# A change to a kernel

A Trainium2 kernel in raw Bass. Each change is traced through the code before it is run; then its result is given, and at the end why.

## The inputs

From the reference program:

~~~python
D_MODEL = 1024
BATCH = 1
SEQ = 512
DEPTH = 1
CHUNK = 64
HEAD_DIM = 64
D_RWKV = 512
D_ATT = 512
D_MIX = D_RWKV + D_ATT
N_RWKV_HEADS = D_RWKV // HEAD_DIM
N_ATT_HEADS = D_ATT // HEAD_DIM
LORA_W = 64
LORA_A = 64
N_LEFT_CHUNKS = 8
BAND = (N_LEFT_CHUNKS + 1) * CHUNK
REL_CLIP = 128
N_REL = CHUNK + REL_CLIP
RMS_EPS = 1e-6
GN_EPS = 64e-5
D_SHIFT = 4 * D_RWKV + LORA_W + LORA_A
D_IN = D_SHIFT + 4 * D_ATT
D_MIX_2 = D_MODEL
SSD_WIDTH = D_MIX_2 // 2
SSD_HEAD_DIM = 64
SSD_HEADS = SSD_WIDTH // SSD_HEAD_DIM
SSD_GROUPS = 2
SSD_STATE = 128
SSD_CONV = 4
SSD_CHUNK = 128
ATTN_WIDTH = D_MIX_2 // 4
ATTN_HEAD_DIM = 64
ATTN_HEADS = ATTN_WIDTH // ATTN_HEAD_DIM
ATTN_BLOCK = 128
CONV_WIDTH = D_MIX_2 - SSD_WIDTH - ATTN_WIDTH
CONV_KERNEL = 31
XBC_WIDTH = SSD_WIDTH + 2 * SSD_GROUPS * SSD_STATE
D_IN_2 = SSD_WIDTH + XBC_WIDTH + SSD_HEADS + 3 * ATTN_WIDTH + ATTN_HEADS + 2 * CONV_WIDTH
N_EXPERT_GROUPS = 4
EXPERTS_PER_GROUP = 8
TOP_K = 2
D_EXPERT = 512
def setup_inputs(seed=0):
    out = dict(first_inputs(seed))
    for name, value in second_inputs(seed + 1).items():
        if name != "x":
            out[name + "_2"] = value
    return out
def setup_inputs(seed=0):
    import zlib
    import numpy as np
    out = dict(_drawn_inputs(seed))
    spreads = {}
    factors = {'b_ada': 3.905,
     'w2': 4.417,
     'k_k': 8.0,
     'k_a': 5.31,
     'lnx_g': 4.336,
     'lnx_b': 8.0,
     'q_norm_g': 8.0,
     'k_norm_g': 8.0,
     'rel_bias': 5.151,
     'norm_mix_g_2': 6.496,
     'ssd_conv_b_2': 7.637,
     'ssd_d_2': 200.0,
     'ssd_norm_g_2': 7.919,
     'fox_f_bias_2': 3.531,
     'fox_norm_g_2': 8.0,
     'cm_conv_b_2': 8.0,
     'cm_ln_g_2': 8.0,
     'cm_ln_b_2': 8.0,
     'norm_ffn_g_2': 5.35,
     'b_router_group_2': 8.0,
     'b_router_expert_2': 8.0,
     'final_norm_g_2': 22.637}
    for name, (base, spread) in spreads.items():
        noise = np.random.default_rng([zlib.crc32(name.encode()), seed]).standard_normal(out[name].shape)
        drawn = base * np.exp(spread * noise) if base else spread * noise
        out[name] = jnp.asarray(drawn.astype(out[name].dtype))
    for name, factor in factors.items():
        out[name] = (out[name] * factor).astype(out[name].dtype)
    return out
~~~

## The kernel

This version passes the check below. Parts that the changes do not touch are left out, as marked.

~~~python
import concourse.bass as bass
from concourse import mybir
from contextlib import ExitStack
P = 128
SEQ, DM = 512, 1024
TT = SEQ // P
KD = DM // P
HD = 64
PAIRS = 4
D_RWKV = 512
N_REL = 192
REL_CLIP, REL_BACK = 128, 63
LEVELS = 7
CONV_K, SSD_K = 31, 4
NE, FE = 32, 512
MT = 64
NOV = 16
# ... lines 18 to 30 left out
def pack_columns(inputs):
    import numpy as np
    out = np.zeros((P, NCOLS), np.float32)
    for name, w in COLS:
        at = COL_AT[name]
# ... lines 36 to 42 left out
        elif name in ("q_norm_g", "k_norm_g"):
            out[:, at] = np.tile(a.reshape(HD), 2)
# ... lines 45 to 60 left out
def build_program(nc, A):
    fp32, i32, u32 = mybir.dt.float32, mybir.dt.int32, mybir.dt.uint32
    ALU, ACT, AX = mybir.AluOpType, mybir.ActivationFunctionType, mybir.AxisListType
    MUL, ADD, SUB, MAX, MIN = ALU.mult, ALU.add, ALU.subtract, ALU.max, ALU.min
    V, S, G, T = nc.vector, nc.scalar, nc.gpsimd, nc.tensor
    ctx = ExitStack()
    with ctx:
        def sb(name, shape, dt=fp32):
            return ctx.enter_context(nc.sbuf_tensor(name, shape, dt))
        def sem(name):
            return ctx.enter_context(nc.semaphore(name))
        X = sb("X", [P, TT, DM])
        hT = sb("hT", [P, KD, SEQ])
        yT = sb("yT", [P, KD, SEQ])
        cols = sb("cols", [P, NCOLS])
        ident = sb("ident", [P, P])
# ... lines 77 to 80 left out
        arena = sb("arena", [P, 36864])
# ... lines 82 to 104 left out
        banks = [ctx.enter_context(nc.psum_tensor(f"bank{i}", [P, 512], fp32)) for i in range(8)]
# ... lines 106 to 307 left out
            def done(self, ins):
                self.n += 1
                ins.then_inc(self.sem, 1)
                self.eng.wait_ge(self.sem, self.n)
# ... lines 312 to 407 left out
        ERL = 127 + 512
        COPIES = 16
        er_dram = nc.dram_tensor("bias_scratch", [8, COPIES, ERL], fp32, kind="Internal").ap()
# ... lines 411 to 477 left out
        CH = lambda c: slice(c * P, (c + 1) * P)
        def sp_block1(sp):
# ... lines 480 to 483 left out
            def load_ada(count):
                for _ in range(count):
                    n = ada_sent[0]
                    g, k = ada_loads[n]
                    w, at, m, _ = ada_groups[g]
# ... lines 489 to 515 left out
        def pool_block1(eng):
            def bias_load(g):
                w, at, m, _ = ada_groups[g]
# ... lines 519 to 521 left out
                src = bass.AP(b.tensor, at * 512, [[512, m], [1, 512]])
                eng.dma_start(ada_bias[0:32 * m:32, :], src).then_inc(s_adaw, 16)
# ... lines 524 to 564 left out
            def mod_io(g):
                w, at, m, _ = ada_groups[g]
# ... lines 567 to 573 left out
            def mod_cols(i, at):
                eng.dma_start(modc[i], mod_dram[at:at + DM].rearrange("(p k) -> p k", k=KD)).then_inc(s_modld, 16)
# ... lines 576 to 599 left out
            for b in range(step):
                src = bass.AP(er_dram.tensor, 127 - b, [[ERL - step, COPIES], [COPIES * ERL, 8], [1, 512]])
                eng.dma_start(bias[b::step, :, :], src).then_inc(s_biasld, 16)
            eng.wait_ge(s_pair, PAIRS)
            eng.dma_start(gateB, bass.AP(mod_dram.tensor, 2 * DM, [[0, P], [1, DM]])).then_inc(s_gateB, 16)
# ... lines 605 to 637 left out
        def dve_xn_tile(i, t):
            V.wait_ge(s_sq_rows, NORM0 + TT * (i - 1) + t + 1)
            if i == 2 and t >= 2:
                V.wait_ge(filled, fill_at[("hT", 2, t - 2, 1)] + 1)
# ... lines 642 to 700 left out
        def pe_ada(g, k):
            w, at, m, c0 = ada_groups[g]
# ... lines 703 to 705 left out
            slot, turn = ada_slot(n)
            T.wait_ge(ada_sem[slot], 16 * (turn + 1))
# ... lines 708 to 711 left out
        def pe_proj(name, rows=P, wait_hT=False):
            bank = fill(name)
            w = chunk_ready(name)
            for k in range(KD):
                if wait_hT:
                    wait_emptied(T, ("hT", 0, k))
# ... lines 718 to 756 left out
        def pe_block1(eng):
# ... lines 758 to 798 left out
            for p in range(PAIRS):
# ... lines 800 to 900 left out
                for c in range(TT):
# ... lines 902 to 910 left out
                    if c + 1 < TT:
# ... lines 912 to 917 left out
                        wait_emptied(eng, ("U", p, c))
# ... lines 919 to 921 left out
                wait_emptied(eng, ("U", p, TT - 1))
# ... lines 923 to 1008 left out
            def values_and_dt(t):
                for half in range(2):
                    wait_emptied(eng, ("hT", 1, t, half))
# ... lines 1012 to 1239 left out
        def dve_ada(g):
            w, at, m, _ = ada_groups[g]
# ... lines 1242 to 1247 left out
        def dve_block1(eng):
# ... lines 1249 to 1261 left out
            dve.done(V.tensor_copy(modc01.rearrange("p (v k) -> p v k", v=2),
                                   banks[ADA_BANK][:, 0:2 * KD].rearrange("p (k v) -> p v k", v=2)))
# ... lines 1264 to 1454 left out
            def out_rows(p, t):
                name = ("O", p, t)
                bank = take(V, name)
                empty(V, "dve", V.tensor_tensor(yT[:, 4 + p, CH(t)], bank[:, 0:P], aegs[:, p % 2, CH(t)], MUL), name)
# ... lines 1459 to 1512 left out
        side = sb("side", [P, 2176])
        mask16 = sb("mask16", [P, 2 * P], mybir.dt.bfloat16)
# ... lines 1515 to 1533 left out
        assert m1.at <= 12352
# ... lines 1535 to 1550 left out
        gate2, out_tmp = arena[:, 8192:8192 + DM], arena[:, 9216:9216 + 512]
        assert m2.at <= RING_AT, m2.at
# ... lines 1553 to 1579 left out
        def pool_block2(eng):
            done = pool.done
            done(G.iota(iota, pattern=[[1, 64]], base=0, channel_multiplier=0, allow_small_or_imprecise_dtypes=True))
            G.memset(half_row[0:MT, :], -4.0)
            done(G.memset(half_row[MT:P, :], -3.0))
            done(G.iota(thr, pattern=[[MT, STEPS]], base=MT, channel_multiplier=0, allow_small_or_imprecise_dtypes=True))
# ... lines 1586 to 1589 left out
            done(G.tensor_copy(ident16, ident[:, :]))
# ... lines 1591 to 1596 left out
            done(G.affine_select(out=sgn12, in_=sgn12, compare_op=ALU.is_gt, fill=-1.0,
# ... lines 1598 to 1605 left out
            def spread(dst, h):
                return eng.dma_start(dst, bass.AP(ac_dram.tensor, h * SEQ, [[0, P], [SEQ, 4], [1, SEQ]]))
# ... lines 1608 to 1611 left out
            eng.dma_start(wrb, bass.AP(A["b_router"].tensor, 0, [[0, P], [1, 36]])).then_inc(s_gate2, 16)
            eng.wait_ge(s_m1free, 1)
            eng.dma_start(gate2, bass.AP(mod_dram.tensor, 5 * DM, [[0, P], [1, DM]])).then_inc(s_gate2, 16)
            for t in range(TT):
                eng.wait_ge(s_xn, NORM0 + TT + t + 1)
                eng.dma_start(xn_dram[CH(t), :], xn_tiles[1][t]).then_inc(s_xnst, 16)
                eng.wait_ge(s_xnst, 16 * (t + 1))
            eng.wait_ge(filled, fill_at[("hT", 2, TT - 1, 1)] + 1)
            eng.sem_inc(s_slots, 1)
# ... lines 1621 to 1627 left out
        def act_block2(eng):
            def copy_out(name, dst, src=None, **kw):
                bank = take(S, name)
                empty(S, "act", S.activation(dst, bank[:, :] if src is None else src(bank), kw.pop("func", ACT.Copy), **kw), name)
# ... lines 1632 to 1688 left out
            def out_rows(i):
                g, t = STEPS_F[i]
                copy_out(("fO", i), fo[:, g, CH(t)], lambda bank: bank[:, 0:P])
# ... lines 1692 to 1775 left out
        def pe_block2(eng):
            for i in range(2):
                pe_proj(("glu_a", i))
                if not i:
                    wait_emptied(eng, ("fvd", TT - 1))
                    bank = fill(("dtf",))
                    for t in range(TT):
                        last = T.matmul(bank[0:12, CH(t)], dt_rows[:, t, :], ident[:, :], start=True, stop=True)
# ... lines 1784 to 1790 left out
            for c in range(TT):
                for a, src in ((0, L12), (1, AC12)):
                    last = T.transpose(bank[:, (2 * c + a) * 12:(2 * c + a + 1) * 12], src[:, CH(c)], ident[0:12, 0:12])
# ... lines 1794 to 1796 left out
            def scores(i):
# ... lines 1798 to 1800 left out
                for h in range(2):
                    r = slice(64 * h, 64 * h + 64)
                    T.matmul(two[h][:, 0:n], fq[r, g, CH(t)], fk[r, g, 0:n], start=True, stop=False)
                for h in range(2):
                    full(T.matmul(two[h][:, CH(t)], ident16, causal16, start=False, stop=True))
            def turn_probs(i):
                t = STEPS_F[i][1]
                for h in range(2):
                    eng.wait_ge(s_fprob, 2 * i + h + 1)
                    bank = fill(("fPT", i, h))
                    for j in range(t + 1):
                        last = T.transpose(bank[:, CH(j)], fsc[:, 2 * (i % 2) + h, CH(j)], ident[:, :])
                    full(last)
            def out_rows(i):
# ... lines 1815 to 1818 left out
                for j in range(t + 1):
                    for h in range(2):
                        last = T.matmul(bank[64 * h:64 * h + 64, 0:P], fv[:, j, (2 * g + h) * HD:(2 * g + h + 1) * HD],
                                        fpt[:, 2 * (i % 2) + h, CH(j)], start=j == 0, stop=j == t)
# ... lines 1823 to 1833 left out
            for n in range(TT):
                bank = fill(("xtok", n))
                for i in range(4):
                    last = T.transpose(bank[:, CH(i)], xc[:, i, CH(n)], ident[:, :])
# ... lines 1838 to 1840 left out
            for n in range(2):
                bank = fill(("cb", n))
                for c in range(TT):
                    last = T.matmul(bank[:, CH(c)], xc[:, 4 + n, CH(c)], xc[:, 6 + n, CH(c)], start=True, stop=True)
                full(last)
            for n in range(2):
                bank = fill(("btok", n))
                for u in range(2):
                    for g in range(2):
                        last = T.transpose(bank[:, CH(2 * u + g)], xc[:, 4 + g, CH(2 * n + u)], ident[:, :])
                full(last)
            def both(name, src):
                bank = fill(name)
                T.matmul(bank[:, :], ones, src[0], start=True, stop=False)
                full(T.matmul(bank[:, :], ones, src[1], start=False, stop=True))
# ... lines 1856 to 1866 left out
            def ssd_rows(i):
# ... lines 1868 to 1870 left out
                for c in range(TT):
                    for u in range(2):
                        hh = 2 * i + u
                        d, cm = ssd_tiles(hh)
                        o = bank[64 * u:64 * u + 64, CH(c)]
                        last = T.matmul(o, xdt[:, c, hh * HD:(hh + 1) * HD], d[:, CH(c)], start=True, stop=c == 0)
                        if c:
                            last = T.matmul(o, prev[:, c - 1, hh * HD:(hh + 1) * HD], cm[:, CH(c)], start=False, stop=True)
# ... lines 1879 to 1893 left out
            lg_bank = banks[bank_of[fill_at[("logits",)]]]
            old, by = fills[bank_before[fill_at[("logits",)]]]
            def logits(t):
                for half in range(2):
                    wait_emptied(eng, ("hT", 2, t, half))
                if not t:
                    eng.wait_ge(emptied[by], given[by][old])
                for k in range(KD):
                    last = T.matmul(lg_bank[:, 36 * t:36 * t + 36], hT[:, k, CH(t)], wr[:, k, :], start=k == 0, stop=k == KD - 1)
                if t == TT - 1:
                    full(last)
            def first_tile():
# ... lines 1906 to 1912 left out
                for half in range(2):
                    pe_out_part(1, 0, half, two[half], (0, 1), False, False)
                eng.wait_ge(s_y2, 2)
                for half in range(2):
# ... lines 1917 to 1922 stand in the diff
            for j in range(1, TT):
                T.matmul(bank[:, j * NE:TT * NE], ones, chosen[:, 0:TT - j, :].rearrange("p t n -> p (t n)"),
                         start=False, stop=j == TT - 1)
            eng.wait_ge(s_chosen, 2)
# ... lines 1927 to 1929 left out
            for n in range(2 * TT):
                last = T.matmul(bank[0:MT, 0:NE + NOV], hot_pos[:, n, :], hot_tile[:, n, :], start=n == 0, stop=n == 2 * TT - 1)
# ... lines 1932 to 1934 left out
            for q in range(2):
                for n in range(2 * TT):
                    last = T.matmul(bank[MT * q:MT * q + MT, 0:NE + NOV], hot_pos[:, n, :], hot_tile[:, n, :], start=n == 0, stop=n == 2 * TT - 1)
            full(last)
        s_y2, s_chosen, s_hot = sem("y2_made"), sem("experts_chosen"), sem("slots_hot")
        def dve_block2(eng):
# ... lines 1941 to 2003 left out
            def decay_logs(h):
                d, sums = ssd_tiles(h)
                for c in range(TT):
                    last = V.tensor_scalar(d[:, CH(c)], sums[:, CH(c)], tk[:, c, 1, h:h + 1], 0.0, SUB, MIN)
# ... lines 2008 to 2120 left out
            eng.sem_inc(s_slots, 2)
# ... lines 2122 to 2141 left out
        iotas = sb("iotas", [P, 68])
# ... lines 2143 to 2154 left out
        r_lg = rt(TT, 36)
        r_ohg, r_eg = rt(TT, 4), rt(TT, 4)
        r_el, r_el2, r_oh1, r_oh2, r_cand = (rt(TT, 8) for _ in range(5))
        r_m, r_m1, r_pg, r_d, r_w1 = (rt(TT) for _ in range(5))
        chosen = rt(TT, NE)
# ... lines 2160 to 2170 stand in the diff
        r_nov, r_incl, r_xs = rt(NE), rt(NE), rt(NE)
        r_t = rt(KT, NE)
        r_qs = rt(KT, STEPS)
        r_rk, r_xk, r_ek, r_q, r_pos, r_tile = (rt(KT) for _ in range(6))
        r_mig, r_mi1, r_mi2 = rt(TT), rt(TT), rt(TT)
        r_v = rt(NE + NOV)
        r_ones = ones[:, 0:NE]
# ... lines 2178 to 2184 stand in the diff
        xn_dram = nc.dram_tensor("xn_scratch", [SEQ, DM], fp32, kind="Internal").ap()
        def bc(a, n):
            return a.rearrange("p (t o) -> p t o", o=1).to_broadcast([P, TT, n])
        def bt(a, n):
            return a.rearrange("p (o n) -> p o n", o=1).to_broadcast([P, TT, n])
        def dve_router(eng):
# ... lines 2191 to 2237 left out
            empty(V, "dve", V.tensor_tensor(r_over, per_row(bank[:, 4 * NE:5 * NE], STEPS), to_rows(thr, NE, STEPS), ALU.is_gt), ("rank",))
            done(V.reduce_sum(r_nov, r_over, AX.X))
            done(V.tensor_tensor_scan(r_incl, r_ones, r_nov, 0.0, MUL, ADD))
            done(V.tensor_tensor(r_xs, r_incl, r_nov, SUB))
# ... lines 2242 to 2245 left out
            done(V.scalar_tensor_tensor(r_pos, r_q, -float(MT), r_rk, MUL, ADD))
            done(V.tensor_tensor(r_xk, r_xk, r_q, ADD))
            done(V.scalar_tensor_tensor(r_xk, r_xk, float(NE - 1), r_ek, ADD, SUB))
            done(V.tensor_scalar(r_q, r_q, 0.0, None, ALU.is_gt))
            done(V.tensor_tensor(r_xk, r_xk, r_q, MUL))
            done(V.tensor_tensor(r_tile, r_xk, r_ek, ADD))
            done(V.tensor_tensor(hot_pos, to_rows(iota, KT, MT), per_row(r_pos, MT), ALU.is_equal))
            V.tensor_tensor(hot_tile, to_rows(iota[:, 0:NE + NOV], KT, NE + NOV), per_row(r_tile, NE + NOV), ALU.is_equal)
            done(V.tensor_tensor(hot_pos.rearrange("p (k t) m -> p k t m", k=2), hot_pos.rearrange("p (k t) m -> p k t m", k=2),
                                 tok1.rearrange("p (a t b) -> p a t b", a=1, b=1).to_broadcast([P, 2, TT, MT]), MUL))
# ... lines 2256 to 2261 stand in the diff
            empty(V, "dve", V.scalar_tensor_tensor(v, bank[0:MT, 0:NE + NOV], -1.0, v, ADD, ADD), ("slots",))
            done(V.tensor_copy(slots[:, 0:NE + NOV], v))
            eng.sem_inc(s_routed, 1)
            second = hot_pos[:, TT:KT, :]
            done(V.tensor_scalar(r_half, second, 0.0, 0.5, ALU.is_gt, MUL))
            done(V.tensor_tensor(second, second, r_half, ADD))
            eng.sem_inc(s_hot, 1)
            bank = take(V, ("places",))
            done(V.tensor_scalar(r_place, bank[:, 0:NE + NOV], 0.0, 8192.0, ALU.is_equal, MUL))
            empty(V, "dve", V.scalar_tensor_tensor(r_place, bank[:, 0:NE + NOV], 4.0, r_place, MUL, ADD), ("places",))
            done(V.tensor_scalar(places, r_place, half_row, None, ADD))
            eng.sem_inc(s_routed, 1)
            done(V.tensor_tensor(r_q, hot_tile[:, :, NE - 1], wts.rearrange("p k t -> p (k t)"), MUL))
            done(V.scalar_tensor_tensor(hot_pos, hot_pos, 0.0, per_row(r_q, MT), ALU.is_gt, MUL))
            done(V.tensor_tensor(last_hot, hot_pos[:, 0:TT, :], hot_pos[:, TT:KT, :], ADD))
# ... lines 2277 to 2283 stand in the diff
        hflat = hT[:, :, :].rearrange("p k t -> p (k t)")
        class Tile:
            def __init__(self, u, xg, xT, hid, hidT, yo):
                self.xg, self.xT = xg, xT.rearrange("p (k m) -> p k m", m=MT)
                self.hid, self.hidT = hid, hidT.rearrange("p (j h m) -> p j h m", h=2, m=MT)
                self.yo = yo
                self.gathered, self.xf, self.stored = (sem(f"{n}_{u}") for n in (
                    "rows_gathered", "x_turned", "rows_stored"))
        class Steps:
            def __init__(self, which):
                (self.xT, self.gate_up, self.exp, self.hid, self.turned, self.hidT, self.down, self.rows,
# ... lines 2295 to 2297 left out
        first, more_ = Steps("first"), Steps("extra")
        tiles = [Tile(u, yflat[0:MT, 1024 * u:1024 * u + 1024], hflat[:, 512 * u:512 * u + 512],
                      hflat[:, 1536 + 256 * u:1792 + 256 * u], yflat[:, 3072 + 256 * u:3328 + 256 * u],
                      hflat[:, 2304 + 512 * u:2816 + 512 * u]) for u in range(U)]
        extra = Tile("extra", side[0:MT, 0:1024], side[:, 1024:1536], side[:, 1536:1792], side[:, 1792:2048],
                     cactB[:, :, :].rearrange("p k m -> p (k m)"))
        w_gu = [[sem(f"gate_up_loaded_{u}_{half}") for half in range(2)] for u in range(U)]
        w_dn = [sem(f"down_loaded_{u}") for u in range(U)]
        s_slots = sem("slots_first_free")
# ... lines 2307 to 2310 left out
        s_picked = [sem("first_indices_picked"), sem("extra_indices_picked")]
        s_placed_col = [sem("first_places_picked"), sem("extra_places_picked")]
        s_extra_kept = sem("extra_rows_kept")
        place_col = sb("place_col", [P, U + 2], u32)
        idx_col = sb("idx_col", [MT, U + 1], u32)
        def stand_alone(eng):
# ... lines 2317 to 2326 stand in the diff
                body(ROUNDS, u, ROUNDS * U + u)
        def before(it, u):
            return (it, u - 1) if u else (it - 1, U - 1)
        def after(it, u):
            return (it, u + 1) if u + 1 < U else (it + 1, 0)
        LAST = before(ROUNDS, REST) if REST else (ROUNDS - 1, U - 1)
        def extras(eng, e, body):
            lo = eng.value_load(ov_first[0:1, bass.ds(e, 1)], min_val=0, max_val=NOV)
            hi = eng.value_load(ov_first[0:1, bass.ds(e + 1, 1)], min_val=0, max_val=NOV)
            with eng.If(lo < hi):
# ... lines 2337 to 2346 stand in the diff
                                  .rearrange("o p a k n -> (o p) a k n")).then_inc(w_gu[u][half], 16)
# ... lines 2348 to 2363 stand in the diff
                    load_down(u, e)
                last_but_one = isinstance(e, int) and e == NE - 2
                if last_but_one:
                    next_down()
                if not (isinstance(e, int) and e == NE - 1):
# ... lines 2369 to 2381 stand in the diff
            eng.wait_ge(extra.stored, 16)
            for u in (1, 2, 0):
                eng.wait_ge(tiles[u].stored, 16 * (ROUNDS + (u < REST - 1)))
            for t in range(TT):
                eng.dma_start(yg[:, 2 * t:2 * t + 2, :], y_dram[2 * P * t:2 * P * t + 2 * P, :]
                              .rearrange("(p k) n -> p k n", k=2)).then_inc(s_fin[t], 16)
            for t in range(TT):
                eng.wait_ge(s_rows, t + 1)
                eng.dma_start(A["out"][CH(t), :], yg[:, 2 * t, :]).then_inc(s_out, 16)
            eng.wait_ge(s_out, 16 * TT)
        def pool_experts(eng):
# ... lines 2393 to 2395 left out
            done(G.memset(yflat[0:MT, 0:3072], 0.0))
            done(G.memset(slots[:, NE + NOV:NE + NOV + 1], 4 * SEQ))
            eng.wait_ge(s_routed, 1)
            def gather(tile, i, e, picked, n):
                G.tensor_copy(idx_col[:, i:i + 1], slots[:, bass.ds(e, 1)]).then_inc(picked, 1)
                eng.wait_ge(picked, n + 1)
                stand_alone(eng)
                eng.indirect_dma_start(tile.xg, None, xn_dram, bass.IndirectOffsetOnAxis(ap=idx_col[:, i:i + 1], axis=0),
                                       bounds_check=SEQ - 1, oob_is_err=False).then_inc(tile.gathered, 16)
            def scatter(tile, steps, i, e, picked, n):
                eng.wait_ge(steps.rows, n + 1)
                G.tensor_copy(place_col[:, i:i + 1], places[:, bass.ds(e, 1)]).then_inc(picked, 1)
                eng.wait_ge(picked, n + 1)
                stand_alone(eng)
                eng.indirect_dma_start(y_half, bass.IndirectOffsetOnAxis(ap=place_col[:, i:i + 1], axis=0), tile.yo, None,
                                       bounds_check=4 * SEQ - 1, oob_is_err=False).then_inc(tile.stored, 16)
            def gather_extra(o):
                eng.wait_ge(extra.xf, o + 1)
                gather(extra, U, o + NE, s_picked[1], o)
            def more(o):
                gather_extra(o + 1)
                scatter(extra, more_, U, o + NE, s_placed_col[1], o)
                eng.wait_ge(extra.stored, (o + 2) * 16)
                stand_alone(eng)
                eng.sem_inc(s_extra_kept, 1)
            def body(it, u, e):
                if not (isinstance(e, int) and e >= NE - 2):
                    it2, u2 = after(*after(it, u))
                    eng.wait_ge(tiles[u2].xf, it2 + 1)
                    gather(tiles[u2], u2, e + 2, s_picked[0], e + 2)
# ... lines 2426 to 2437 stand in the diff
            gather_extra(0)
            for q in range(2):
                eng.dma_start(gate_rows[MT * q:MT * q + MT, :],
                              bass.AP(mod_dram.tensor, 8 * DM + 512 * q, [[0, MT], [1, 512]])).then_inc(s_gateB, 16)
            done(G.memset(extra.yo, 0.0))
            eng.wait_ge(s_routed, 2)
            done(G.tensor_copy(place_col[:, U + 1:U + 2], places[:, NE - 1:NE]))
# ... lines 2445 to 2450 stand in the diff
        yg = slot_w[2][:, 0:8192].rearrange("p (n d) -> p n d", d=DM)
        finalG = slot_w[2][:, 8192:9216]
        diag = slot_w[2][:, 9216:9472].rearrange("p (k n) -> p k n", n=P)
        sel_at = [yflat[:, 3840:3968], yflat[:, 3968:4096], hflat[:, 3840:3968], hflat[:, 3968:4096]]
        sum_banks = [(banks[3], banks[5]), (banks[7], banks[4]), (banks[2], banks[6]), (banks[0], banks[1])]
        ss_half = [tiny(TT), tiny(TT)]
# ... lines 2457 to 2469 stand in the diff
                    last = T.transpose(banks[bank][:, MT * k:MT * k + MT], tile.xg[:, k::KD], ident[0:MT, 0:MT])
                last.then_inc(tile.xf, 1)
            def gate_up(tile, steps, u, n, ub, it=None):
                eng.wait_ge(steps.xT, n + 2)
                for k in range(KD):
                    if it is not None and k % 4 == 0:
                        eng.wait_ge(w_gu[u][k // 4], (it + 1) * 16)
                    for h in range(2):
                        last = T.matmul(banks[1 + ub][MT * h:MT * h + MT, :], tile.xT[:, k, :],
                                        wgu[u][:, k // 4, :, k % 4, 256 * h:256 * h + 256], start=k == 0, stop=k == KD - 1)
                last.then_inc(steps.gate_up, 1)
            def turn_hidden(tile, steps, n):
                eng.wait_ge(steps.hid, n + 1)
                for j in range(2):
                    last = T.transpose(banks[4][:, CH(j)], tile.hid[:, CH(j)], ident[:, :])
                last.then_inc(steps.turned, 1)
            def down(tile, steps, u, n, db=None):
                eng.wait_ge(steps.hidT, n + 1)
                for a in range(4):
                    h, j = divmod(a, 2)
                    for q in range(2):
# ... lines 2491 to 2501 stand in the diff
                    turn_hidden(extra, more_, o)
                    eng.wait_ge(w_dn[u], (it + 1) * 16)
                    down(extra, more_, u, o, ub)
# ... lines 2505 to 2511 stand in the diff
                if last:
# ... lines 2513 to 2520 stand in the diff
                if not begun and not last:
# ... lines 2522 to 2528 stand in the diff
                    spread = T.matmul(banks[4 * half][:, :], ones_row, gain_row[:, 512 * half:512 * half + 512], start=True, stop=True)
                spread.then_inc(s_spread, 1)
            def add_x(t, stop):
                for half in range(2):
                    ins = T.matmul(sum_banks[t][half][:, :], ident[:, :], X[:, t, 512 * half:512 * half + 512],
                                   start=not stop, stop=stop)
                return ins
            def add_last(t, start, stop):
                for half in range(2):
                    r = slice(MT * half, MT * half + MT)
                    ins = T.matmul(sum_banks[t][half][:, :], sel_at[t][r, :], tiles[LAST[1]].yo[r, :], start=start, stop=stop)
                return ins
            def sums():
                eng.wait_ge(s_added, 1)
                add_x(0, False)
                eng.wait_ge(s_copied, 1)
                eng.wait_ge(first.rows, NE)
# ... lines 2546 to 2551 left out
                    add_x(t, True).then_inc(s_x3, 1)
                eng.wait_ge(s_fin[3], 16)
                for k in range(2):
                    for half in range(2):
# ... lines 2556 to 2567 stand in the diff
            finish(LAST[0], LAST[1], NE - 1)
            sums()
        def act_experts(eng):
            def gate_exp(tile, steps, ub, n):
                eng.wait_ge(steps.gate_up, n + 2)
                S.activation(tile.hid, banks[1 + ub][:, 0:256], ACT.Exp, scale=-1.0).then_inc(steps.exp, 1)
                eng.wait_ge(steps.own, n * 2 + 1)
                S.activation(tile.hid, tile.hid, ACT.Ln).then_inc(steps.exp, 1)
                eng.wait_ge(steps.exp, n * 3 + 2)
                S.activation(tile.hid, tile.hid, ACT.Exp, scale=-1.0).then_inc(steps.exp, 1)
            def hidden_out(tile, steps, n):
                eng.wait_ge(steps.turned, n + 1)
# ... lines 2580 to 2586 stand in the diff
                    eng.wait_ge(s_spread, 2)
                    for half in range(2):
# ... lines 2589 to 2602 stand in the diff
            A2, B2 = (a.rearrange("p (k o) -> p k o", o=1).to_broadcast([P, KD, MT]) for a in (AB[2], modc[4]))
            for steps in (first, more_):
                eng.sem_inc(steps.xT, 1)
            def rows_in(tile, steps, n, turn, bank=0):
                eng.wait_ge(tile.xf, turn + 2)
                V.tensor_tensor(tile.xT, b3(banks[bank][:, :], MT), A2, MUL).then_inc(steps.xT_own, 1)
                eng.wait_ge(steps.xT_own, n + 1)
                V.tensor_tensor(tile.xT, tile.xT, B2, ADD).then_inc(steps.xT, 1)
            def clamped(tile, steps, n):
                eng.wait_ge(steps.exp, n * 3 + 1)
                V.tensor_scalar(tile.hid, tile.hid, 1.0e18, 1.0, MIN, ADD).then_inc(steps.own, 1)
            def hidden(tile, steps, ub, n):
                bank = banks[1 + ub]
                eng.wait_ge(steps.exp, n * 3 + 3)
                V.tensor_tensor(tile.hid, tile.hid, bank[:, 0:256], MUL).then_inc(steps.own, 1)
                eng.wait_ge(steps.own, n * 2 + 2)
                V.tensor_tensor(tile.hid, tile.hid, bank[:, 256:512], MUL).then_inc(steps.hid, 1)
            def rows_gated(tile, steps, u, n, turn):
                eng.wait_ge(steps.down, n + 2)
                if tile is extra:
                    eng.wait_ge(s_extra_kept, turn + 1)
                elif not isinstance(turn, int) or turn:
# ... lines 2625 to 2635 stand in the diff
                        dve.done(V.tensor_scalar(diag[:, k, :], ident[:, :], wts[:, k, TT - 1:TT], None, MUL))
                clamped(tiles[u], first, e)
                if not last:
                    it1, u1 = after(it, u)
                    rows_in(tiles[u1], first, e + 1, it1)
# ... lines 2641 to 2646 stand in the diff
                    rows_in(extra, more_, o + 1, o + 1, 1 + (ub + 1) % U)
                    hidden(extra, more_, ub, o)
# ... lines 2649 to 2655 stand in the diff
            add_rows(eng, 1)
            add_rows(eng, 2)
        def act_final(eng):
            for t in range(TT):
                eng.wait_ge(s_x3, t + 1)
# ... lines 2661 to 2668 left out
        def dve_final(eng):
            eng.wait_ge(s_copied, 2)
# ... lines 2671 to 2739 left out
~~~

## The check

Each version is built for the chip and then run in the instruction-level simulator with its race detector on. The run must end, and the outputs must be finite and agree with the reference within bounds. A version can fail by a data race, a semaphore race, a deadlock, NaN or inf, wrong values, a read of memory that it has not written, or a refusal by the build. The simulator fills memory that was never written with NaN and refuses most reads of bytes that still belong to an earlier tile.

## Change 1, to the kernel above

~~~diff
--- before.py
+++ after.py
@@ -1917,6 +1917,8 @@
                     pe_out_part(1, 0, half, two[half], (2, 3), False, True)
             eng.wait_ge(s_wo, 128)
             pe_out(1, lambda t: None, first_tile, logits)
+            for tile in (*tiles, extra):
+                eng.sem_inc(tile.xf, 1)
             eng.wait_ge(s_chosen, 1)
             bank = fill(("rank",))
             T.matmul(bank[:, 0:TT * NE], tri[:, 0, :], chosen.rearrange("p t n -> p (t n)"), start=True, stop=False)
@@ -2160,11 +2162,12 @@
         STEPS = SEQ // MT - 1
         thr = tiny(STEPS)
         half_row = tiny()
-        r_half = hT[:, 2, 0:TT * MT].rearrange("p (n m) -> p n m", m=MT)
+        r_half = hT[:, 7, 0:TT * MT].rearrange("p (n m) -> p n m", m=MT)
         r_place = hT[:, 3, 0:NE + NOV]
+        r_kept = hT[0:1, 3, 64:64 + NE - 3]
         KT = 2 * TT
-        hot_pos = hT[:, 0, :].rearrange("p (n m) -> p n m", m=MT)
-        hot_tile = hT[:, 1, 0:8 * (NE + NOV)].rearrange("p (n m) -> p n m", m=NE + NOV)
+        hot_pos = hT[:, 6, :].rearrange("p (n m) -> p n m", m=MT)
+        hot_tile = hT[:, 5, 0:8 * (NE + NOV)].rearrange("p (n m) -> p n m", m=NE + NOV)
         r_oh = rt(KT, NE)
         r_sum = rt(NE)
         r_over = rt(NE, STEPS)
@@ -2178,7 +2181,8 @@
         places = iotas[:, 0:NE + NOV]
         wts = sb("wts", [P, 2, TT])
         slots = sb("slots", [MT, NE + NOV + 1], u32)
-        ov_first = sb("ov_first", [1, NE + 1], i32)
+        ov_first = sb("ov_first", [1, 2 * NE - 2], i32)
+        KEPT_AT = NE + 1
         last_hot = hT[:, 4, 0:TT * MT].rearrange("p (t m) -> p t m", m=MT)
         s_rt_in, s_rt_exp, s_routed = sem("router_ready_for_exp"), sem("router_exp_made"), sem("routed")
         s_xnst = sem("xn_stored")
@@ -2256,6 +2260,8 @@
             eng.sem_inc(s_hot, 1)
             V.tensor_copy(ov_first[:, 0:NE], r_xs[0:1, :])
             V.tensor_copy(ov_first[:, NE:NE + 1], r_incl[0:1, NE - 1:NE])
+            dve.done(V.scalar_tensor_tensor(r_kept, r_nov[0:1, 0:NE - 3], 0.0, r_incl[0:1, 0:NE - 3], ALU.is_gt, MUL))
+            V.tensor_copy(ov_first[:, KEPT_AT:KEPT_AT + NE - 3], r_kept)
             bank = take(V, ("slots",))
             v = r_v[0:MT]
             done(V.tensor_scalar(v, bank[0:MT, 0:NE + NOV], 0.0, 1024.0, ALU.is_equal, MUL))
@@ -2277,7 +2283,8 @@
             eng.sem_inc(s_routed, 1)
         U = 3
         ROUNDS, REST = NE // U, NE % U
-        slot_w = [arena[:, 12288 * at:12288 * (at + 1)] for at in (1, 2, 0)]
+        slot_w = [arena[:, 12288 * at:12288 * (at + 1)] for at in (2, 0, 1)]
+        first_slot = lambda e: (e + U - 1) % U
         wgu = [w[:, 0:8192].rearrange("p (h a k n) -> p h a k n", h=2, a=2, k=KD // 2) for w in slot_w]
         wdn = [w[:, 8192:12288].rearrange("p (a n) -> p a n", a=4) for w in slot_w]
         yflat = yT[:, :, :].rearrange("p k t -> p (k t)")
@@ -2317,10 +2324,10 @@
             eng.sem_inc(s_passed, 1)
         def experts(eng, body):
             for u in range(U):
-                body(0, u, u)
+                body(1, u, U + u)
             later_experts(eng, body)
         def later_experts(eng, body):
-            with eng.Fori(1, ROUNDS) as it:
+            with eng.Fori(2, ROUNDS) as it:
                 for u in range(U):
                     body(it, u, it * U + u)
             for u in range(REST):
@@ -2337,10 +2344,11 @@
                 with eng.Fori(lo, hi) as o:
                     body(o)
         def sp_experts(eng):
-            def extras_before(e):
-                if isinstance(e, int):
-                    return eng.value_load(ov_first[0:1, e:e + 1], min_val=0, max_val=NOV)
-                return eng.value_load(ov_first[0:1, bass.ds(e, 1)], min_val=0, max_val=NOV)
+            def slot_before(e):
+                p = (1, 2, 0)[e - U] if isinstance(e, int) and e < 2 * U else e - U
+                at = KEPT_AT + p
+                src = ov_first[0:1, at:at + 1] if isinstance(e, int) else ov_first[0:1, bass.ds(at, 1)]
+                return p, eng.value_load(src, min_val=0, max_val=NOV)
             def load_gate_up(u, e):
                 for half in range(2):
                     eng.dma_start(wgu[u][:, half, :, :, :], A["w_gu"][bass.ds(e, 1), :, half, :, :, :]
@@ -2348,16 +2356,16 @@
             def load_down(u, e):
                 eng.dma_start(wdn[u], A["w_down"][bass.ds(e, 1)].rearrange("o p a n -> (o p) a n")).then_inc(w_dn[u], 16)
             def next_gate_up(u, e):
-                n = extras_before(e - 2)
-                eng.wait_ge(first.gate_up, e - 1)
+                p, n = slot_before(e)
+                eng.wait_ge(first.gate_up, p + 2)
                 stand_alone(eng)
                 eng.wait_ge(more_.gate_up, n + 1)
                 stand_alone(eng)
                 load_gate_up(u, e)
             def body(it, u, e):
                 def next_down():
-                    n = extras_before(e - 2)
-                    eng.wait_ge(first.down, e - 1)
+                    p, n = slot_before(e)
+                    eng.wait_ge(first.down, p + 2)
                     stand_alone(eng)
                     eng.wait_ge(more_.down, n + 1)
                     stand_alone(eng)
@@ -2369,13 +2377,13 @@
                     next_gate_up(after(it, u)[1], e + 1)
                 if not last_but_one:
                     next_down()
-            for u in range(U):
-                eng.wait_ge(s_slots, 2 if u < 2 else 3)
-                load_gate_up(u, u)
-                load_down(u, u)
+            for e in range(U):
+                eng.wait_ge(s_slots, 2 if e < 2 else 3)
+                load_gate_up(first_slot(e), e)
+                load_down(first_slot(e), e)
             eng.wait_ge(s_routed, 1)
             next_gate_up(0, U)
-            later_experts(eng, body)
+            experts(eng, body)
             n = eng.value_load(ov_first[0:1, NE:NE + 1], min_val=0, max_val=NOV)
             eng.wait_ge(s_extra_kept, n + 1)
             stand_alone(eng)
@@ -2426,12 +2434,11 @@
                 last = isinstance(e, int) and e == NE - 1
                 if not last:
                     extras(eng, e, more)
-                if not (isinstance(e, int) and e == 0):
-                    it0, u0 = before(it, u)
-                    scatter(tiles[u0], first, u0, e - 1, s_placed_col[0], e - 1)
+                it0, u0 = before(it, u)
+                scatter(tiles[u0], first, u0, e - 1, s_placed_col[0], e - 1)
                 if last:
                     extras(eng, e, more)
-            for u in range(2):
+            for u in range(U):
                 eng.wait_ge(tiles[u].xf, 1)
                 gather(tiles[u], u, u, s_picked[0], u)
             done(G.memset(extra.xg, 0.0))
@@ -2445,6 +2452,13 @@
             eng.indirect_dma_start(y_half, bass.IndirectOffsetOnAxis(ap=place_col[:, U + 1:U + 2], axis=0), extra.yo, None,
                                    bounds_check=4 * SEQ - 1, oob_is_err=False).then_inc(extra.stored, 16)
             eng.sem_inc(s_extra_kept, 1)
+            for u in range(2):
+                eng.wait_ge(tiles[u].xf, 2)
+                gather(tiles[u], u, U + u, s_picked[0], U + u)
+            for e in range(U - 1):
+                scatter(tiles[e], first, e, e, s_placed_col[0], e)
+            for e in range(U):
+                extras(eng, e, more)
             experts(eng, body)
         s_spread, s_copied = sem("last_places_then_gain_spread"), sem("last_places_then_gain_copied")
         gain_row, ones_row = yflat[64:65, 0:DM], yflat[64:65, DM:DM + P]
@@ -2457,13 +2471,12 @@
         def pe_experts(eng):
             for by in ("act", "dve"):
                 eng.wait_ge(emptied[by], len(given[by]))
-            for tile in (*tiles, extra):
-                eng.sem_inc(tile.xf, 1)
             for steps in (first, more_):
                 eng.sem_inc(steps.gate_up, 1)
                 eng.sem_inc(steps.down, 1)
-            def turn_rows(tile, steps, n, turn, bank=0):
-                eng.wait_ge(steps.xT, n + 1)
+            def turn_rows(tile, steps, n, turn, bank=0, bank_free=False):
+                if not bank_free:
+                    eng.wait_ge(steps.xT, n + 1)
                 eng.wait_ge(tile.gathered, (turn + 1) * 16)
                 stand_alone(eng)
                 for k in range(KD):
@@ -2491,11 +2504,38 @@
                         last = T.matmul(banks[5 + (u if db is None else db)][MT * q:MT * q + MT, :], tile.hidT[:, j, h, :],
                                         wdn[u][:, a, 512 * q:512 * q + 512], start=a == 0, stop=a == 3)
                 last.then_inc(steps.down, 1)
+            def turn_last_hot():
+                eng.wait_ge(s_routed, 3)
+                for t in range(TT):
+                    for q in range(2):
+                        turned = T.matmul(banks[6][MT * q:MT * q + MT, CH(t)], last_hot[:, t, :], ident[:, :], start=True, stop=True)
+                turned.then_inc(s_spread, 1)
+            def first_experts():
+                def down_first(e):
+                    eng.wait_ge(w_dn[first_slot(e)], 16)
+                    down(tiles[e], first, first_slot(e), e, e)
+                turn_rows(tiles[0], first, 0, 0)
+                turn_rows(tiles[1], first, 1, 0, 7, True)
+                gate_up(tiles[0], first, first_slot(0), 0, 0, 0)
+                turn_last_hot()
+                turn_rows(tiles[2], first, 2, 0)
+                gate_up(tiles[1], first, first_slot(1), 1, 1, 0)
+                turn_rows(extra, more_, 0, 0, 5)
+                turn_hidden(tiles[0], first, 0)
+                gate_up(tiles[2], first, first_slot(2), 2, 2, 0)
+                down_first(0)
+                turn_hidden(tiles[1], first, 1)
+                turn_rows(tiles[0], first, U, 1)
+                eng.wait_ge(s_copied, 1)
+                down_first(1)
+                turn_hidden(tiles[2], first, 2)
+                down_first(2)
+                for e in range(U):
+                    overflow(0, first_slot(e), e, (e + 1) % U)
             def finish(it, u, e):
                 eng.wait_ge(w_dn[u], (it + 1) * 16)
                 down(tiles[u], first, u, e)
-            def overflow(it, u, e):
-                ub = (u + 1) % U
+            def overflow(it, u, e, ub):
                 def more(o):
                     gate_up(extra, more_, u, o, ub)
                     turn_rows(extra, more_, o + 1, o + 1, 1 + (ub + 1) % U)
@@ -2505,7 +2545,7 @@
                 extras(eng, e, more)
             def body(it, u, e):
                 it0, u0 = before(it, u)
-                begun = isinstance(e, int) and e == 0
+                begun = isinstance(e, int) and e == U
                 last = isinstance(e, int) and e == NE - 1
                 if not begun:
                     turn_hidden(tiles[u0], first, e - 1)
@@ -2513,8 +2553,6 @@
                     finish(it0, u0, e - 1)
                     spread_gain()
                 gate_up(tiles[u], first, u, e, u, it)
-                if begun:
-                    turn_rows(extra, more_, 0, 0, 5)
                 if not last:
                     it1, u1 = after(it, u)
                     turn_rows(tiles[u1], first, e + 1, it1)
@@ -2522,7 +2560,7 @@
                     finish(it0, u0, e - 1)
                 if last:
                     eng.wait_ge(s_copied, 2)
-                overflow(it, u, e)
+                overflow(it, u, e, (u + 1) % U)
             def spread_gain():
                 eng.wait_ge(s_gateB, 16 + 48)
                 for half in range(2):
@@ -2556,12 +2594,7 @@
                         ins = T.matmul(sum_banks[3][half][:, :], diag[:, k, :], yg[:, 6 + k, 512 * half:512 * half + 512],
                                        start=False, stop=k == 1)
                 ins.then_inc(s_x3, 1)
-            eng.wait_ge(s_routed, 3)
-            for t in range(TT):
-                for q in range(2):
-                    turned = T.matmul(banks[6][MT * q:MT * q + MT, CH(t)], last_hot[:, t, :], ident[:, :], start=True, stop=True)
-            turned.then_inc(s_spread, 1)
-            turn_rows(tiles[0], first, 0, 0)
+            first_experts()
             experts(eng, body)
             turn_hidden(tiles[LAST[1]], first, NE - 1)
             add_x(3, False)
@@ -2580,7 +2613,7 @@
                 S.activation(tile.hidT.rearrange("p j h m -> p (j h m)"), banks[4][:, 0:256], ACT.Copy).then_inc(steps.hidT, 1)
             def body(it, u, e):
                 it0, u0 = before(it, u)
-                begun = isinstance(e, int) and e == 0
+                begun = isinstance(e, int) and e == U
                 if not begun:
                     hidden_out(tiles[u0], first, e - 1)
                 if isinstance(e, int) and e == NE - 1:
@@ -2589,14 +2622,24 @@
                         last = S.activation(finalG[:, 512 * half:512 * half + 512], banks[4 * half][:, :], ACT.Copy)
                     last.then_inc(s_copied, 1)
                 gate_exp(tiles[u], first, u, e)
+                more_rows(u, e)
+            def more_rows(u, e):
                 def more(o):
                     gate_exp(extra, more_, (u + 1) % U, o)
                     hidden_out(extra, more_, o)
                 extras(eng, e, more)
+            gate_exp(tiles[0], first, 0, 0)
             eng.wait_ge(s_spread, 1)
             for half, at in enumerate((yflat, hflat)):
                 last = S.activation(at[:, 3840:4096], banks[6][:, 256 * half:256 * half + 256], ACT.Copy)
             last.then_inc(s_copied, 1)
+            gate_exp(tiles[1], first, 1, 1)
+            hidden_out(tiles[0], first, 0)
+            gate_exp(tiles[2], first, 2, 2)
+            hidden_out(tiles[1], first, 1)
+            hidden_out(tiles[2], first, 2)
+            for e in range(U):
+                more_rows(e, e)
             experts(eng, body)
             hidden_out(tiles[LAST[1]], first, NE - 1)
         def dve_experts(eng):
@@ -2625,11 +2668,8 @@
                     eng.wait_ge(tile.stored, turn * 16)
                 V.tensor_tensor(tile.yo, banks[5 + u][:, :], gate_rows, MUL).then_inc(steps.rows, 1)
             def body(it, u, e):
-                begun, last = isinstance(e, int) and e == 0, isinstance(e, int) and e == NE - 1
+                begun, last = isinstance(e, int) and e == U, isinstance(e, int) and e == NE - 1
                 it0, u0 = before(it, u)
-                if begun:
-                    rows_in(extra, more_, 0, 0, 5)
-                    eng.wait_ge(extra.stored, 16)
                 if last:
                     rows_gated(tiles[u0], first, u0, e - 1, it0)
                     for k in range(2):
@@ -2641,6 +2681,8 @@
                 hidden(tiles[u], first, u, e)
                 if not begun and not last:
                     rows_gated(tiles[u0], first, u0, e - 1, it0)
+                more_rows(u, e)
+            def more_rows(u, e):
                 ub = (u + 1) % U
                 def more(o):
                     clamped(extra, more_, o)
@@ -2649,7 +2691,22 @@
                     rows_gated(extra, more_, ub, o, o)
                 extras(eng, e, more)
             rows_in(tiles[0], first, 0, 0)
+            rows_in(tiles[1], first, 1, 0, 7)
             eng.wait_ge(s_gateB, 16 + 48)
+            clamped(tiles[0], first, 0)
+            hidden(tiles[0], first, 0, 0)
+            rows_in(tiles[2], first, 2, 0)
+            clamped(tiles[1], first, 1)
+            rows_in(extra, more_, 0, 0, 5)
+            hidden(tiles[1], first, 1, 1)
+            clamped(tiles[2], first, 2)
+            hidden(tiles[2], first, 2, 2)
+            rows_in(tiles[0], first, U, 1)
+            eng.wait_ge(extra.stored, 16)
+            for e in range(U):
+                rows_gated(tiles[e], first, e, e, 0)
+            for e in range(U):
+                more_rows(e, e)
             experts(eng, body)
             add_rows(eng, 0)
             rows_gated(tiles[LAST[1]], first, LAST[1], NE - 1, LAST[0])
~~~

### Trace

1. The hunks, in order.
 - PE block 2: `sem_inc(tile.xf, 1)` moves ahead of the rank matmuls.
 - Scratch: `r_half` goes to hT row 7, `hot_pos` to 6, `hot_tile` to 5. `r_kept` is new in hT row 3, columns 64 to 92.
 - `ov_first` grows to 62 entries, with `KEPT_AT` = 33.
 - Router: writes `r_kept` and copies it to `ov_first`.
 - `slot_w` is reordered and `first_slot` is added.
 - `experts` starts at `body(1, u, U + u)` and the loop at 2.
 - SP: `slot_before` replaces `extras_before`; the first loads use `first_slot`.
 - Pool: three first gathers, then two more gathers, two scatters and the extras of experts 0 to 2.
 - PE: `bank_free`, `turn_last_hot` and `first_experts`; `overflow` takes `ub`.
 - ACT and DVE: unrolled prologues and `more_rows`.

2. `ov_first` indices. The largest expert loaded later is 31, so p = 28 and the entry is 33 + 28 = 61, the last of 62. `r_kept` has NE - 3 = 29 values, 0 to 28. It is written with `dve.done` before the copy reads it. The copy precedes the later `done(V.tensor_copy(slots...))` and `sem_inc(s_routed, 1)`. The index range and the ordering close.

3. Weight slots. `first_slot` gives 2, 0, 1 for experts 0, 1, 2. Expert 3 goes to slot 0 with p = 1 and waits for `first.gate_up` >= 3, which is the initial 1 plus experts 0 and 1. Expert 4 takes slot 1 with p = 2, and expert 5 slot 2 with p = 0. Expert 6 takes slot 0 with p = 3. `w_gu[0]` stands at 16 after expert 1 and at 32 after expert 3, and `body` with it = 1 waits for 32. An expert with overflow has kept = incl, so `more_.gate_up` >= incl + 1 covers its last extra. One without overflow gives 0 and a wait for 1. The reuse of slots is sound.

4. Scratch against tiles. `hid` of tile 0 is hflat 1536:1792, over `r_place` and `r_kept`. ACT writes it after `first.gate_up` >= 2, and that gate_up follows DVE's `rows_in(0)`, which follows the router. `last_hot` is hflat 2048:2304, the `hid` of tile 2. ACT writes that after `gate_up` >= 4, and `turn_last_hot` precedes gate_up 2 on PE. The Trainium skill's TensorE page states that matmuls complete in program order. `hot_pos`, `hot_tile` and `r_half` overlap `yo`, which `rows_gated` writes on DVE after the router. All three are covered.

5. Does the early `xf` increment let a gather in too soon? Pool also waits for `s_routed` >= 1, which depends on the slots matmuls after the projection. The tile gathers write yflat 0:3072, which the waits cover. The placement of `rt` is left out, so nothing is claimed about `side` beyond that.

6. Semaphore counts of the prologue. `first.xT` is 1 at the start and becomes 2, 3, 4 after experts 0, 1, 2. `turn_rows(tiles[2], ..., 2, 0)` waits for 3, and `turn_rows(tiles[0], first, U, 1)` for 4. Tile 0's `xf` is 1, 2 after its first turn and 3 after its second; Pool's gather of expert 3 waits for 2 and DVE's `rows_in(..., U, 1)` for 3. `s_picked[0]` reaches 5 before `body(1, 0, 3)`, which gathers expert 5 with n = 5. Scatters 0 and 1 come first, and body 3 scatters 2. No cycle appears in these waits.

7. PSUM bank 4. `turn_hidden(1)` comes after `down_first(0)`, which waits for `hidT` >= 1, so ACT has copied the first result. `turn_hidden(2)` follows `down_first(1)` likewise. Bank 6 holds the turned `last_hot` until `s_copied` >= 1, and `down_first(1)` comes after that wait. Bank 7 is read by `rows_in(1)`, which precedes the `rows_in(2)` that gate_up 2 waits for; `down_first(2)` is later still.

8. Bank 5. PE issues `turn_rows(extra, more_, 0, 0, 5)`, then `turn_hidden(tiles[0])`, gate_up 2 and `down_first(0)`. The last writes `banks[5 + 0]`. DVE reads bank 5 in `rows_in(extra, more_, 0, 0, 5)`. What makes the write wait for that read?
 - `turn_hidden` 0 waits for `first.hid` >= 1, raised by `hidden(0)`, ahead of the extra's `rows_in` on DVE.
 - gate_up 2 waits for `first.xT` >= 4, raised by `rows_in(tiles[2])`, also ahead of it.
 - `down` waits for `first.hidT` >= 1, raised by ACT's `hidden_out(0)`. ACT does that after `gate_exp(1)`, whose Ln waits for `first.own` >= 3.

9. Count `own`: clamped 0 gives 1, hidden 0 gives 2, clamped 1 gives 3. DVE's order is `clamped(tiles[1])`, then `rows_in(extra, ..., 5)`, then `hidden(tiles[1])`. So `own` >= 3 proves only the instruction just before the read of bank 5. The remaining waits include `w_dn[2]` >= 16, a weight load, and `turned` >= 1, from PE. The extra's `rows_in` raises `more_.xT_own` and `more_.xT`. No PE wait on `more_.xT` above its initial value, and none on `hid` >= 2, stands before `down_first(0)`. The first wait that covers the read is in `turn_hidden(tiles[1])`, after the down. The old body had the extra's `rows_in` before `clamped(0)`, so hid 0 covered it.

10. Nothing therefore orders DVE's read of bank 5 before PE's overwriting matmuls, over the same partitions. ACT's Ln, Exp and copy, and the gate_up matmuls, usually give DVE time, but that is timing, not an order. The Trainium skill's PSUM page says that a TensorE write and a VectorE read of one bank and quadrant must be guarded by a semaphore.

11. Overflow banks. For expert 0, `ub` = 1: gate_up writes bank 2, the next turn bank 3 and down bank 6. `turn_hidden(2)` waited for hid 3, so banks 1 to 3 are free. The extra's down follows `more_.hid`, which DVE raises after `rows_gated` 0 to 2. DVE and ACT use the same `ub`. This part holds.

12. Weighing: the slots, counts and overlays come out right. The one open pair is the bank 5 read of the extra rows against the first down projection. It exists in every run, whatever the routing, and a detector that follows semaphores should report it before any value goes wrong. The forecast is a data race on PSUM bank 5.

Verdict before the run: it fails with a data race (chance of passing: 17 in 100).

### Result

The version failed with a data race.

~~~text
PsumBankConflict: PSUM bank conflict (core 0): PE WRITE(bank5) and the earlier DVE READ(bank5) both use PSUM bank 5, partitions 0-31, and nothing orders them: the earlier instruction is DVE instruction #858 and engine PE is only synchronized with DVE instructions through #857.
Prior Instruction I-11531 : DVE TensorTensor wait:S[x_turned_extra]>=2 out=[dt.float32@side_set+1024:[[2176, 128], [1, 512]]] in=[dt.float32@bank5_set:[[512, 128], [1, 512]], dt.float32@small_set+96:[[176, 128], [1, 8], [0, 64]]] op=AluOpType.mult  update:S[extra_xT_scaled]++1
Current Instruction I-8033 :  PE Matmult wait:S[first_hiddenT_made]>=1 out=[dt.float32@bank5_set:[[512, 64], [1, 512]]] in=[dt.float32@arena_set+20480:[[36864, 128], [1, 512]], dt.float32@yT_set+3072:[[4096, 128], [1, 64]]] start_tensor_calc=True stop_tensor_calc=False tile_size=(128, 64) tile_position=(0, 0) 
~~~

## Trying a fix

Steps 8 and 9 found it: DVE #858, the extra tile's multiply reading `bank5`, is unordered before PE's `down_first(0)`, whose wait reaches only DVE #857, likely `clamped(tiles[1])`. PE needs proof of that read; `more_.xT` >= 2 supplies it without moving work on DVE.

~~~diff
--- before.py
+++ after.py
@@ -2524,4 +2524,5 @@
                 turn_hidden(tiles[0], first, 0)
                 gate_up(tiles[2], first, first_slot(2), 2, 2, 0)
+                eng.wait_ge(more_.xT, 2)
                 down_first(0)
                 turn_hidden(tiles[1], first, 1)
~~~

`more_.xT` starts at 1 and reaches 2 only when the extra `rows_in` has finished, its second instruction having waited for the read. DVE needs only the extra turn and `gate_exp(1)`'s first Exp, both fed by PE work before the new wait, so no cycle forms. The next increment comes from a later DVE `rows_in`, so the count is safe. Banks 4, 6 and 7 recount as ordered; the remaining risk is a fault in left-out lines or later overflow work that this early stop hid. Chance of passing: 83 in 100.

The patched version passed the check.

The run confirms that the wait orders the bank 5 read before `down_first(0)`; the patched version was not run on a chip. It cures the fault and keeps every reordering, but PE also waits for the extra tile's ADD, where `more_.xT_own` >= 1 would do. Putting the extra `rows_in` ahead of `clamped(tiles[1])` is another place. The try's "DVE needs only the extra turn and `gate_exp(1)`'s first Exp" is false: `s_gateB` and Pool's gathers are needed too, though Pool issues these before anything that depends on the new wait, so no cycle forms.

## Why change 1 failed

A count that a VectorE instruction raises on completion proves that instruction and those before it in the VectorE queue, never the next one. By the Trainium skill's PSUM page, an overlapping TensorE write and VectorE read of one bank and quadrant collide and give wrong data, so a chip run could be harmed; not run. In the passing kernel the extra's `rows_in` preceded `clamped` of expert 0, so its `hid` covered the read.

The trace in hindsight. The forecast was right. Steps 8 to 10 decided it, above all the count of `own` to 3, which stops one DVE instruction short of the read. Step 5 left the placement of `rt` open, because its lines are left out, and said so. The other closures (slots, `xT`, `xf`, banks 4, 6 and 7, the overflow banks) fit the patched version, which adds one PE wait and passes.

To carry over. When a prologue is unrolled and engine calls are reordered, take each PSUM bank's next writer and count the semaphore values it waits for back to the reader's queue: the waits must prove the read itself, or a later compute instruction of its queue, and not only the instruction before it.
